# A change to a kernel

A Trainium2 kernel in Tile. Each change is traced through the code before it is run; then its result is given, and at the end why.

## The inputs

From the reference program:

~~~python
D_MODEL = 1024
BATCH = 1
SEQ = 1024
DEPTH = 1
DEC_BATCH = 8
DEC_SEQ = 4
PAST_LEN = 2048
PAGE_SIZE = 128
N_HEADS = 8
N_KV_HEADS = 2
HEAD_DIM = 64
GQA_GROUP = N_HEADS // N_KV_HEADS
ATTN_WIDTH = N_HEADS * HEAD_DIM
KV_WIDTH = N_KV_HEADS * HEAD_DIM
WINDOW = 128
CHUNK = 128
N_GATE_GROUPS = 4
GMLP_WIDTH = D_MODEL - ATTN_WIDTH
GROUP_CH = GMLP_WIDTH // N_GATE_GROUPS
PROJ_WIDTH = ATTN_WIDTH + 2 * KV_WIDTH + 2 * GMLP_WIDTH
D_FF = 2816
RMS_EPS = 1e-6
FFN_RESIDUAL = 0.5
kernel_name = "hymba_gmlp_swa_sink_macaron_step"
_first_inputs = setup_inputs
_narrow_inputs = setup_inputs
~~~

The reference program's inputs, by name, type and shape:

~~~text
x_prompt: float32 [1, 1024, 1024]
x_sample: float32 [8, 4, 1024]
cache_k: float32 [1, 8, 128, 2, 64]
cache_v: float32 [1, 8, 128, 2, 64]
ffn1_norm: float32 [1, 1024]
ffn1_w_gate: float32 [1, 1024, 2816]
ffn1_w_up: float32 [1, 1024, 2816]
ffn1_w_down: float32 [1, 2816, 1024]
mix_norm: float32 [1, 1024]
w_in: float32 [1, 1024, 1792]
attn_sinks: float32 [1, 8]
gmlp_v_norm: float32 [1, 4, 128]
gmlp_w_spatial: float32 [1, 4, 128, 128]
gmlp_b_spatial: float32 [1, 4, 128]
attn_out_norm: float32 [1, 512]
gmlp_out_norm: float32 [1, 512]
w_out: float32 [1, 1024, 1024]
ffn2_norm: float32 [1, 1024]
ffn2_w_gate: float32 [1, 1024, 2816]
ffn2_w_up: float32 [1, 1024, 2816]
ffn2_w_down: float32 [1, 2816, 1024]
final_norm: float32 [1024]
~~~

## The kernel

This version passes the check below.

~~~python
from contextlib import ExitStack
import numpy as np
import concourse.bass as bass
import concourse.tile as tile
from concourse import bacc, mybir
from concourse.bass_utils import run_bass_kernel_spmd
from concourse.masks import make_identity
F32 = mybir.dt.float32
F32R = mybir.dt.float32r
AF = mybir.ActivationFunctionType
ALU = mybir.AluOpType
AX = mybir.AxisListType
PSUM = bass.MemoryType.PSUM
D = 1024
NF = 22
NT = 1056
T = [512, 544]
T0 = [0, 512]
PIECES = [(0, 0, 512), (1, 0, 256), (1, 256, 288)]
HPIECES = [[p for p in PIECES if p[0] == h] for h in range(2)]
GROUPS = [list(range(i, min(i + 4, NF))) for i in range(0, NF, 4)]
NEG = 1.0e30
GELU_A = 0.044715 ** 0.5
GELU_C = 0.7978845608028654
def build(nc, tc, ctx, A):
    dbl = ctx.enter_context(tc.tile_pool(name="dbl", bufs=32))
    wp = ctx.enter_context(tc.tile_pool(name="w", bufs=3))
    cp = ctx.enter_context(tc.tile_pool(name="c", bufs=1))
    tp = ctx.enter_context(tc.tile_pool(name="tmp", bufs=7))
    sp = ctx.enter_context(tc.tile_pool(name="small", bufs=4))
    ps = ctx.enter_context(tc.tile_pool(name="ps", bufs=8, space=PSUM))
    V, S, G, PE = nc.vector, nc.scalar, nc.gpsimd, nc.tensor
    load = nc.sync.dma_start
    def dtile(nm, shape=(128, 2, 544), dt=F32):
        return dbl.tile(list(shape), dt, tag="d", name=nm)
    def tmp(nm, dt=F32):
        return tp.tile([128, 544], dt, tag="tmp", name=nm)
    def pst(nm):
        return ps.tile([128, 512], F32, tag="ps", name=nm)
    def small(nm, n=4, p=128):
        return sp.tile([p, n], F32, tag=f"s_{nm}", name=nm)
    class Quad:
        def __init__(self, nm, n, dt=F32):
            self.t = [dtile(f"{nm}{i}", dt=dt) for i in range(n // 2)]
        def __call__(self, k, o, n):
            return self.t[k // 2][:, k % 2, o:o + n]
    ones = cp.tile([128, 128], F32, name="ones")
    V.memset(ones, 1.0)
    ident = cp.tile([128, 128], F32, name="ident")
    make_identity(nc, ident[:])
    gains = cp.tile([128, 40], F32, name="gains")
    rst = cp.tile([128, NT], F32, name="rst")
    def wload(src, parts=1):
        raw = wp.tile([128, 1024], F32, tag="raw", name="raw")
        hi = wp.tile([128, 1024], F32R, tag="whi", name="whi")
        lo = wp.tile([128, 1024], F32R, tag="wlo", name="wlo")
        n = 1024 // parts
        for i in range(parts):
            c = slice(i * n, (i + 1) * n)
            load(raw[:, c], src[:, c])
            S.copy(hi[:, c], raw[:, c])
            V.tensor_sub(lo[:, c], raw[:, c], hi[:, c].bitcast(F32))
        return hi, lo
    def mm3(p, n, w, xh, xl, ks, o, wcol=lambda k: k * 128):
        last = 3 * len(ks) - 1
        for i, k in enumerate(ks):
            for j, (a, b) in enumerate(((0, xh), (0, xl), (1, xh))):
                c = wcol(k)
                PE.matmul(p[:, :n], lhsT=w[a][:, c:c + 128], rhs=b(k, o, n), start=(3 * i + j == 0), stop=(3 * i + j == last))
    class Prep:
        def __init__(self, X, g0):
            self.X, self.g0 = X, g0
            self.hi, self.lo, self.acc = [None] * 2, [None] * 2, [None] * 2
        def start(self, h):
            self.hi[h] = Quad(f"xh{h}", 8, F32R)
            self.lo[h] = Quad(f"xl{h}", 8, F32R)
        def chunk(self, h, k):
            n = T[h]
            if k == 0:
                self.start(h)
                self.acc[h] = tmp("acc")
            x, hi = self.X[h](k, 0, n), self.hi[h](k, 0, n)
            g = gains[:, self.g0 + k:self.g0 + k + 1]
            S.activation(hi, x, AF.Copy, scale=g)
            V.scalar_tensor_tensor(self.lo[h](k, 0, n), x, g, hi.bitcast(F32), op0=ALU.mult, op1=ALU.subtract)
            squares(self.acc[h], x, n, k == 0)
        def rstd(self, h):
            for hh, o, n in HPIECES[h]:
                p = pst("pn")
                PE.matmul(p[:, :n], lhsT=ones, rhs=self.acc[h][:, o:o + n], start=True, stop=True)
                rsqrt(rst[:, T0[h] + o:T0[h] + o + n], p[:, :n], n, 1.0 / D, 1e-6)
    def squares(acc, x, n, first):
        if first:
            S.activation(acc[:, :n], x, AF.Square)
        else:
            s = tmp("sq")
            S.activation(s[:, :n], x, AF.Square)
            G.tensor_add(acc[:, :n], acc[:, :n], s[:, :n])
    def rsqrt(r, v_in, n, mul, eps):
        v, s = tmp("v"), tmp("s")
        V.tensor_scalar(v[:, :n], v_in, mul, eps, op0=ALU.mult, op1=ALU.add)
        S.activation(s[:, :n], v[:, :n], AF.Sqrt)
        V.reciprocal(r, s[:, :n])
        V.tensor_mul(s[:, :n], r, r)
        V.scalar_tensor_tensor(s[:, :n], s[:, :n], -0.5, v[:, :n], op0=ALU.mult, op1=ALU.mult)
        V.scalar_tensor_tensor(r, s[:, :n], 1.5, r, op0=ALU.add, op1=ALU.mult)
    def rs(h, o, n):
        return rst[:, T0[h] + o:T0[h] + o + n]
    def ffn(X, P, wgu, wd, w0, first, done):
        def gate(f, w, hs):
            for h, o, n in hs:
                p = pst("pg")
                mm3(p, n, w, P.hi[h], P.lo[h], range(8), o)
                first(h)
                r = rs(h, o, n)
                a = tmp("A")
                V.tensor_mul(a[:, :n], p[:, :n], r)
                S.activation(a[:, :n], a[:, :n], AF.Silu)
                V.tensor_mul(a[:, :n], a[:, :n], r)
                As[f, h, o] = a
        def up(f, fi, w, hs):
            for h, o, n in hs:
                p = pst("pu")
                mm3(p, n, w, P.hi[h], P.lo[h], range(8), o)
                a = As.pop((f, h, o))
                V.tensor_mul(a[:, :n], p[:, :n], a[:, :n])
                S.copy(HH[h](fi, o, n), a[:, :n])
                V.tensor_sub(HL[h](fi, o, n), a[:, :n], HH[h](fi, o, n).bitcast(F32))
        As = {}
        for gi, fs in enumerate(GROUPS):
            F = len(fs)
            HH = [Quad("hh", F, F32R) for _ in range(2)]
            HL = [Quad("hl", F, F32R) for _ in range(2)]
            for fi, f in enumerate(fs):
                if f == 0:
                    w1 = wload(wgu[f, 1])
                    for h in range(2):
                        gate(f, w0, HPIECES[h])
                        up(f, fi, w1, HPIECES[h])
                    continue
                gate(f, wload(wgu[f, 0]), PIECES)
                up(f, fi, wload(wgu[f, 1]), PIECES)
            per = 8 // F
            def down(w, d, h, o, n):
                p = pst("pd")
                mm3(p, n, w, HH[h], HL[h], range(F), o, lambda k: (k * per + d % per) * 128)
                x = X[h](d, o, n)
                V.scalar_tensor_tensor(x, p[:, :n], 0.5, x, op0=ALU.mult, op1=ALU.add)
            tiles = [wd[gi, :, t * 1024:(t + 1) * 1024] for t in range(F)]
            if gi + 1 < len(GROUPS):
                for t in range(F):
                    w = wload(tiles[t])
                    for d in range(t * per, (t + 1) * per):
                        for h, o, n in PIECES:
                            down(w, d, h, o, n)
            else:
                ws = [wload(s) for s in tiles]
                for h, o, n in PIECES:
                    for d in range(8):
                        down(ws[d // per], d, h, o, n)
                        if (h, o, n) == HPIECES[h][-1]:
                            done(h, d)
    w0 = wload(A["f1_gu"][0, 0], parts=4)
    load(gains, A["gains"])
    X = [Quad(f"x{h}", 8) for h in range(2)]
    P1 = Prep(X, 0)
    for h in range(2):
        for k in range(8):
            load(X[h](k, 0, T[h]), A["x"][k, :, T0[h]:T0[h] + T[h]])
    for h in range(2):
        for k in range(8):
            P1.chunk(h, k)
    def once(P):
        pending = {0, 1}
        def f(h):
            if h in pending:
                pending.discard(h)
                P.rstd(h)
        return f
    dist = cp.tile([128, 256], F32, name="dist")
    nslope = [-(2.0 ** -(h + 1)) for h in range(8)]
    sinks = cp.tile([128, 8], F32, name="sinks")
    nsinks = cp.tile([128, 8], F32, name="nsinks")
    vn = cp.tile([128, 4, 128], F32, name="vn")
    gate_c = dtile("gate_c", (128, 2, 4, 128))
    bsp, wt = gate_c[:, 0], gate_c[:, 1]
    bss = cp.tile([128, 4, 32], F32, name="bss")
    wts = cp.tile([32, 4, 32], F32, name="wts")
    sinks_s = cp.tile([32, 2], F32, name="sinks_s")
    KT = cp.tile([128, NT], F32, name="KT")
    VT = cp.tile([128, 9, 128], F32, name="VT")
    def mixer_consts():
        load(dist, A["dist"])
        load(sinks, A["sinks"])
        load(vn, A["vn"])
        load(bsp, A["bsp"])
        load(wt, A["wt"])
        load(bss, A["bss"])
        load(wts, A["wts"])
        load(sinks_s[:, 0:1], A["sinks_s"])
        V.tensor_scalar_mul(nsinks, sinks, -1.0)
        V.tensor_scalar_mul(sinks_s[:, 1:2], sinks_s[:, 0:1], -1.0)
        G.affine_select(out=wt, in_=wt, compare_op=ALU.is_ge, fill=0.0, base=0, pattern=[[0, 4], [1, 128]], channel_multiplier=-1)
        w4 = wts.rearrange("p g (b t) -> p g b t", b=8)
        G.affine_select(out=w4, in_=w4, compare_op=ALU.is_ge, fill=0.0, base=0, pattern=[[0, 4], [4, 8], [1, 4]], channel_multiplier=-1)
        G.affine_select(out=w4, in_=w4, compare_op=ALU.is_ge, fill=0.0, base=0, pattern=[[0, 4], [-4, 8], [0, 4]], channel_multiplier=1)
    QT, UT, GNS = [None] * 2, [None] * 2, [None]
    def gelu2(y, p, r, n):
        s = tmp("gs")
        V.tensor_mul(y, p, r)
        S.activation(s[:, :n], y, AF.Square, scale=GELU_A)
        V.scalar_tensor_tensor(s[:, :n], s[:, :n], 1.0, y, op0=ALU.add, op1=ALU.mult)
        S.activation(s[:, :n], s[:, :n], AF.Tanh, scale=GELU_C)
        V.scalar_tensor_tensor(y, s[:, :n], 1.0, y, op0=ALU.add, op1=ALU.mult)
    def proj(P, h, c, first):
        w = wload(A["w_in"][c])
        kind, i = ("k", 0) if c == 0 else ("v", 0) if c == 1 else ("q", c - 2) if c < 6 else ("u", c - 6) if c < 10 else ("g", c - 10)
        y = tmp("pv") if kind in "vg" else None
        for hh, o, n in HPIECES[h]:
            p = pst("pp")
            mm3(p, n, w, P.hi[h], P.lo[h], range(8), o)
            first(h)
            r = rs(h, o, n)
            pp = p[:, :n]
            if kind == "k":
                V.tensor_mul(KT[:, T0[h] + o:T0[h] + o + n], pp, r)
            elif kind == "v":
                V.tensor_mul(y[:, o:o + n], pp, r)
            elif kind == "q":
                V.scalar_tensor_tensor(QT[h](i, o, n), pp, 0.125, r, op0=ALU.mult, op1=ALU.mult)
            elif kind == "u":
                gelu2(UT[h](i, o, n), pp, r, n)
            else:
                gelu2(y[:, o:o + n], pp, r, n)
        if kind == "k" and h == 1:
            p = pst("pt")
            PE.transpose(p[:, 0:128], KT[:, 896:1024], ident)
            PE.transpose(p[:32, 128:256], KT[:, 1024:1056], ident)
            t = tmp("kt")
            S.copy(t[:, :128], p[:, :128])
            S.copy(t[:32, 128:256], p[:32, 128:256])
            load(A["pk"], t[:, :128])
            load(A["skn"], t[:32, 128:256])
        if kind in "vg":
            p = pst("pt")
            for j in range(4):
                PE.transpose(p[:, j * 128:(j + 1) * 128], y[:, j * 128:(j + 1) * 128], ident)
            if h == 1:
                p2 = pst("pt2")
                PE.transpose(p2[:32, :128], y[:, 512:544], ident)
            if kind == "v":
                S.copy(VT[:, 4 * h:4 * h + 4, :], p.rearrange("p (j c) -> p j c", j=4))
                if h == 1:
                    S.copy(VT[:32, 8, :], p2[:32, :128])
                    load(A["pv"], VT[:, 7, :])
                    load(A["svn"], VT[:32, 8, :])
            else:
                spatial(h, i, p, 128, 4, tmp("gn")[:, :512].rearrange("p (j c) -> p j c", j=4), bsp, wt, 0)
                if h == 1:
                    if i == 0:
                        GNS[0] = tmp("gns")[:32, :512].rearrange("p (g c) -> p g c", g=4)
                    spatial(h, i, p2, 32, 1, GNS[0][:, i:i + 1, :], bss, wts, 512)
                    if i == 3:
                        load(A["scv"], GNS[0])
    def spatial(h, g, p, np_, nj, gn, bias, w, o):
        ss, r, t = small("gss"), small("gr"), small("gt")
        junk = tmp("junk")
        for j in range(nj):
            S.activation(junk[:np_, :128], p[:np_, j * 128:(j + 1) * 128], AF.Square, accum_out=ss[:np_, j:j + 1])
        a, b, c = ss[:np_, :nj], r[:np_, :nj], t[:np_, :nj]
        V.tensor_scalar(a, a, 1.0 / 128, 4e-6, op0=ALU.mult, op1=ALU.add)
        V.tensor_scalar(c.bitcast(mybir.dt.int32), a.bitcast(mybir.dt.int32), 1, None, op0=ALU.arith_shift_right)
        V.tensor_scalar(b.bitcast(mybir.dt.int32), c.bitcast(mybir.dt.int32), -1, 0x5F3759DF, op0=ALU.mult, op1=ALU.add)
        for _ in range(4):
            V.tensor_mul(c, b, b)
            V.scalar_tensor_tensor(c, c, -0.5, a, op0=ALU.mult, op1=ALU.mult)
            V.scalar_tensor_tensor(b, c, 1.5, b, op0=ALU.add, op1=ALU.mult)
        for j in range(nj):
            V.scalar_tensor_tensor(gn[:, j, :], p[:np_, j * 128:(j + 1) * 128], r[:np_, j:j + 1], vn[:np_, g, :], op0=ALU.mult, op1=ALU.mult)
        pm = pst("pm")
        for j in range(nj):
            PE.matmul(pm[:, j * np_:(j + 1) * np_], lhsT=gn[:, j, :], rhs=w[:, g, :], start=True, stop=True)
        n = nj * np_
        m = tmp("mix")
        mv = m[:, :n].rearrange("p (j i) -> p j i", j=nj)
        V.tensor_add(mv, pm[:, :n].rearrange("p (j i) -> p j i", j=nj), bias[:, g:g + 1, :].to_broadcast([128, nj, np_]))
        u = UT[h](g, o, n)
        V.scalar_tensor_tensor(u, m[:, :n], 0.5, u, op0=ALU.mult, op1=ALU.mult)
    def attention(b, c):
        h, o = b // 4, 128 * (b % 4)
        nk = 256 if b else 128
        ks = 128 * (b - 1) if b else 0
        rows = slice(64 * c, 64 * c + 64)
        Pt = dtile("P", (128, 4, 256))
        mx, nm, sm = small("mx"), small("nm"), small("sm")
        for j in range(2):
            s = pst("sc")
            for i in range(2):
                g = 2 * j + i
                PE.matmul(s[:, i * 256:i * 256 + nk], lhsT=QT[h](g, o, 128)[rows], rhs=KT[rows, ks:ks + nk], start=True, stop=True)
            for i in range(2):
                g = 2 * j + i
                V.scalar_tensor_tensor(Pt[:, g, :nk], dist[:, 256 - nk:], nslope[4 * c + g], s[:, i * 256:i * 256 + nk], op0=ALU.mult, op1=ALU.add)
        V.tensor_reduce(mx, Pt[:, :, :nk], axis=AX.X, op=ALU.max)
        V.scalar_tensor_tensor(nm, mx, -1.0, nsinks[:, 4 * c:4 * c + 4], op0=ALU.mult, op1=ALU.min)
        for g in range(4):
            S.activation(Pt[:, g, :nk], Pt[:, g, :nk], AF.Exp, bias=nm[:, g:g + 1], accum_out=sm[:, g:g + 1])
        V.tensor_add(mx, nm, sinks[:, 4 * c:4 * c + 4])
        S.activation(mx, mx, AF.Exp)
        V.tensor_add(sm, sm, mx)
        V.reciprocal(sm, sm)
        for g in range(4):
            V.tensor_scalar_mul(Pt[:, g, :nk], Pt[:, g, :nk], sm[:, g:g + 1])
        PT = dtile("PT", (128, 2, 512))
        po = pst("po")
        for kc in range(nk // 128):
            pt = pst("ptr")
            for g in range(4):
                PE.transpose(pt[:, g * 128:(g + 1) * 128], Pt[:, g, kc * 128:(kc + 1) * 128], ident)
            S.copy(PT[:, kc, :], pt)
            PE.matmul(po, lhsT=VT[:, ks // 128 + kc, :], rhs=PT[:, kc, :], start=(kc == 0), stop=(kc == nk // 128 - 1))
        for t in range(2):
            S.copy(QT[h].t[t][rows, :, o:o + 128], po[rows, t * 256:(t + 1) * 256].rearrange("p (g q) -> p g q", g=2))
    def sample_attention():
        ck = dtile("ck", (128, 8, 128))
        cv = dtile("cv", (128, 8, 128))
        load(ck, A["ckT"])
        load(cv, A["cvK"])
        bc = tmp("bc")[:32, :128]
        load(bc, A["sb_c"])
        bn = tmp("bn")[:32, :256].rearrange("p (b k) -> p b k", b=8)
        load(bn, A["sb_n"])
        bd = tmp("bd")[:, :256].rearrange("p (b r) -> p b r", b=8)
        V.memset(bd, 0.0)
        for c in range(2):
            rows = slice(64 * c, 64 * c + 64)
            for g in range(4):
                V.tensor_copy(bd[rows, :, 16 * c + 4 * g:16 * c + 4 * g + 4], QT[1](g, 512, 32)[rows].rearrange("p (b t) -> p b t", b=8))
        Sc = dtile("Sc", (32, 8, 128))
        Sn = tmp("Sn")[:32, :256].rearrange("p (b k) -> p b k", b=8)
        for j in range(2):
            s = pst("ssc")
            for i in range(4):
                PE.matmul(s[:32, i * 128:(i + 1) * 128], lhsT=bd[:, 4 * j + i, :], rhs=ck[:, 4 * j + i, :], start=True, stop=True)
            V.tensor_add(Sc[:, 4 * j:4 * j + 4, :], s[:32].rearrange("p (b k) -> p b k", b=4), bc.unsqueeze(1).to_broadcast([32, 4, 128]))
        s = pst("ssn")
        for b in range(8):
            PE.matmul(s[:32, b * 32:(b + 1) * 32], lhsT=bd[:, b, :], rhs=KT[:, 1024:1056], start=True, stop=True)
        V.tensor_add(Sn, s[:32, :256].rearrange("p (b k) -> p b k", b=8), bn)
        mc, mn, nm, es = (small(x, 8, 32) for x in ("smc", "smn", "snm", "ses"))
        V.tensor_reduce(mc, Sc, axis=AX.X, op=ALU.max)
        V.tensor_reduce(mn, Sn, axis=AX.X, op=ALU.max)
        V.tensor_max(mc, mc, mn)
        V.tensor_scalar(mc, mc, sinks_s[:, 0:1], None, op0=ALU.max)
        V.tensor_sub(Sc, Sc, mc.unsqueeze(2).to_broadcast([32, 8, 128]))
        V.tensor_sub(Sn, Sn, mc.unsqueeze(2).to_broadcast([32, 8, 32]))
        S.activation(Sc, Sc, AF.Exp)
        S.activation(Sn, Sn, AF.Exp)
        S.activation(es, mc, AF.Exp, bias=sinks_s[:, 0:1], scale=-1.0)
        V.tensor_reduce(mn, Sc, axis=AX.X, op=ALU.add)
        V.tensor_reduce(nm, Sn, axis=AX.X, op=ALU.add)
        V.tensor_add(es, es, mn)
        V.tensor_add(es, es, nm)
        V.reciprocal(es, es)
        V.tensor_mul(Sc, Sc, es.unsqueeze(2).to_broadcast([32, 8, 128]))
        V.tensor_mul(Sn, Sn, es.unsqueeze(2).to_broadcast([32, 8, 32]))
        p1 = pst("sp1")
        p2 = pst("sp2")
        for b in range(8):
            PE.transpose(p1[:, b * 32:(b + 1) * 32], Sc[:, b, :], ident[:32, :32])
            PE.transpose(p2[:32, b * 32:(b + 1) * 32], Sn[:, b, :], ident[:32, :32])
        t1, t2 = tmp("spt"), tmp("snt")
        S.copy(t1[:, :256], p1[:, :256])
        S.copy(t2[:32, :256], p2[:32, :256])
        po = pst("spo")
        for b in range(8):
            c = slice(b * 32, (b + 1) * 32)
            PE.matmul(po[:, c], lhsT=cv[:, b, :], rhs=t1[:, c], start=True, stop=False)
            PE.matmul(po[:, c], lhsT=VT[:32, 8, :], rhs=t2[:32, c], start=False, stop=True)
        pv = po[:, :256].rearrange("p (b c g t) -> p c g b t", b=8, c=2, g=4)
        for c in range(2):
            rows = slice(64 * c, 64 * c + 64)
            for g in range(4):
                V.tensor_copy(QT[1](g, 512, 32)[rows].rearrange("p (b t) -> p b t", b=8), pv[rows, c, g])
    def split_out(h, which):
        src, g0 = (QT[h], 16) if which == 0 else (UT[h], 20)
        n = T[h]
        hi, lo = Quad(f"ah{which}", 4, F32R), Quad(f"al{which}", 4, F32R)
        acc = tmp("oacc")
        for k in range(4):
            x, g = src(k, 0, n), gains[:, g0 + k:g0 + k + 1]
            S.activation(hi(k, 0, n), x, AF.Copy, scale=g)
            V.scalar_tensor_tensor(lo(k, 0, n), x, g, hi(k, 0, n).bitcast(F32), op0=ALU.mult, op1=ALU.subtract)
            squares(acc, x, n, k == 0)
        r = tmp("orst")
        for hh, o, m in HPIECES[h]:
            p = pst("pno")
            PE.matmul(p[:, :m], lhsT=ones, rhs=acc[:, o:o + m], start=True, stop=True)
            rsqrt(r[:, o:o + m], p[:, :m], m, 1.0 / 512, 1e-6)
        return hi, lo, r
    def out_proj(h, parts, done):
        for d in range(8):
            w = wload(A["w_out"][d])
            for hh, o, n in HPIECES[h]:
                for which in (1, 0):
                    hi, lo, r = parts[which]
                    p = pst("pw")
                    mm3(p, n, w, hi, lo, range(4), o, lambda k: (4 * which + k) * 128)
                    t = tmp("wo")
                    V.tensor_mul(t[:, :n], p[:, :n], r[:, o:o + n])
                    x = X[h](d, o, n)
                    G.tensor_add(x, x, t[:, :n])
            done(h, d)
    Pm = Prep(X, 8)
    ffn(X, P1, A["f1_gu"], A["f1_d"], w0, once(P1), Pm.chunk)
    mixer_consts()
    pm_first = once(Pm)
    parts = [[None, None], [None, None]]
    QT[0], UT[0] = Quad("q", 4), Quad("u", 4)
    for c in [0, 1, 6, 7, 8, 9, 10, 11, 12, 13, 2, 3, 4, 5]:
        proj(Pm, 0, c, pm_first)
    todo = [(b, c) for b in range(4) for c in range(2)]
    for n, c in enumerate([0, 1, 6, 7, 8, 9, 2, 3, 4, 5, 10, 11, 12, 13]):
        if c == 0:
            parts[0][1] = split_out(0, 1)
        if n < 4:
            attention(*todo.pop(0))
            attention(*todo.pop(0))
        if n == 4:
            parts[0][0] = split_out(0, 0)
        if c == 6:
            UT[1] = Quad("u", 4)
        if c == 2:
            QT[1] = Quad("q", 4)
        proj(Pm, 1, c, pm_first)
        if n >= 10:
            b = 4 + n - 10
            attention(b, 0)
            attention(b, 1)
    sample_attention()
    P2 = Prep(X, 24)
    out_proj(0, parts[0], P2.chunk)
    parts[1][1] = split_out(1, 1)
    parts[1][0] = split_out(1, 0)
    out_proj(1, parts[1], P2.chunk)
    load(A["skc"], A["ck"][:, 4:128, :])
    load(A["svc"], A["cv"][:, 4:128, :])
    w0 = wload(A["f2_gu"][0, 0])
    fin = {}
    def last(h, d):
        n = T[h]
        if d == 0:
            fin[h] = tmp("facc")
        squares(fin[h], X[h](d, 0, n), n, d == 0)
        if d < 7:
            return
        r = tmp("frst")
        for hh, o, m in HPIECES[h]:
            p = pst("pnf")
            PE.matmul(p[:, :m], lhsT=ones, rhs=fin[h][:, o:o + m], start=True, stop=True)
            rsqrt(r[:, o:o + m], p[:, :m], m, 1.0 / D, 1e-6)
        for k in range(8):
            x = X[h](k, 0, n)
            V.scalar_tensor_tensor(x, x, gains[:, 32 + k:33 + k], r[:, :n], op0=ALU.mult, op1=ALU.mult)
            load(A["y"][k, :, T0[h]:T0[h] + n], x)
    ffn(X, P2, A["f2_gu"], A["f2_d"], w0, once(P2), last)
def _heads():
    return np.concatenate([np.arange(64) + 64 * (4 * c + g) for g in range(4) for c in range(2)])
def _ktile(w):
    n = w.shape[1] // 128
    return w.reshape(8, 128, n, 128).transpose(2, 1, 0, 3).reshape(n, 128, 1024)
def _down(w):
    out = np.zeros((len(GROUPS), 128, 4096), np.float32)
    for i, fs in enumerate(GROUPS):
        F = len(fs)
        per = 8 // F
        t = w[fs[0] * 128:(fs[-1] + 1) * 128].reshape(F, 128, F, per * 128)
        out[i, :, :F * 1024] = t.transpose(1, 2, 0, 3).reshape(128, F * 1024)
    return out
def _cols(*vs):
    return np.concatenate([v.reshape(8, 128).T for v in vs], axis=1)
def layout(i):
    i = {k: np.asarray(v) for k, v in i.items()}
    a = {}
    x = np.concatenate([i["x_prompt"].reshape(1024, D), i["x_sample"].reshape(32, D)])
    a["x"] = x.T.reshape(8, 128, NT)
    for n in (1, 2):
        a[f"f{n}_gu"] = np.stack([_ktile(i[f"ffn{n}_w_gate"][0]), _ktile(i[f"ffn{n}_w_up"][0])], axis=1)
        a[f"f{n}_d"] = _down(i[f"ffn{n}_w_down"][0])
    hd = _heads()
    w = i["w_in"][0]
    a["w_in"] = _ktile(np.concatenate([w[:, 512:768], w[:, :512][:, hd], w[:, 768:]], axis=1))
    w = i["w_out"][0]
    a["w_out"] = _ktile(np.concatenate([w[:512][hd], w[512:]]))
    out_norm = np.concatenate([i["attn_out_norm"][0][hd], i["gmlp_out_norm"][0]])
    a["gains"] = _cols(i["ffn1_norm"][0], i["mix_norm"][0], out_norm, i["ffn2_norm"][0], i["final_norm"])
    a["sinks"] = np.tile(i["attn_sinks"][0][None], (128, 1))
    a["sinks_s"] = np.repeat(i["attn_sinks"][0], 4)[:, None]
    a["vn"] = np.tile(i["gmlp_v_norm"][0][None], (128, 1, 1))
    a["bsp"] = np.tile(i["gmlp_b_spatial"][0][None], (128, 1, 1))
    a["bss"] = np.tile(i["gmlp_b_spatial"][0][None, :, :4], (128, 1, 8))
    wt = i["gmlp_w_spatial"][0].transpose(2, 0, 1)
    a["wt"] = wt
    a["wts"] = np.tile(wt[:4, :, :4], (8, 1, 8))
    ck, cv = i["cache_k"].reshape(8, 128, 128), i["cache_v"].reshape(8, 128, 128)
    a["ck"], a["cv"] = ck, cv
    a["ckT"] = ck.transpose(2, 0, 1)
    a["cvK"] = cv.transpose(1, 0, 2)
    q, k = np.arange(128)[:, None], np.arange(256)[None]
    d = 128 + q - k
    a["dist"] = np.where((d >= 0) & (d < 128), d, NEG)
    r, k = np.arange(32)[:, None], np.arange(128)[None]
    d, slope = 128 + r % 4 - k, 2.0 ** -(r // 4 + 1.0)
    a["sb_c"] = np.where(d < 128, -slope * d, -NEG)
    r, b, k = np.arange(32)[:, None, None], np.arange(8)[None, :, None], np.arange(32)[None, None]
    d, slope = r % 4 - k % 4, 2.0 ** -(r // 4 + 1.0)
    a["sb_n"] = np.where((k // 4 == b) & (d >= 0), -slope * d, -NEG)
    return {k: np.ascontiguousarray(v, np.float32) for k, v in a.items()}
OUTS = {"y": (8, 128, NT), "pk": (128, 128), "pv": (128, 128), "skc": (8, 124, 128), "svc": (8, 124, 128),
        "skn": (32, 128), "svn": (32, 128), "scv": (32, 4, 128)}
def program(shapes):
    nc = bacc.Bacc("TRN2", target_bir_lowering=False, num_devices=1)
    aps = {k: nc.dram_tensor(k, s, F32, kind="ExternalInput").ap() for k, s in shapes.items()}
    aps.update({k: nc.dram_tensor(k, s, F32, kind="ExternalOutput").ap() for k, s in OUTS.items()})
    with tile.TileContext(nc) as tc, ExitStack() as ctx:
        build(nc, tc, ctx, aps)
    return nc
def kernel(**inputs):
    arrays = layout(inputs)
    nc = program({k: v.shape for k, v in arrays.items()})
    r = run_bass_kernel_spmd(nc, [arrays], core_ids=[0]).results[0]
    y = np.ascontiguousarray(r["y"].reshape(D, NT).T)
    kv = [np.concatenate([r[f"s{c}c"], r[f"s{c}n"].reshape(8, 4, 128)], axis=1).reshape(1, 8, 128, 2, 64) for c in "kv"]
    return (y[:1024].reshape(1, 1024, D), y[1024:].reshape(8, 4, D),
            r["pk"].reshape(1, 1, 128, 2, 64), r["pv"].reshape(1, 1, 128, 2, 64),
            kv[0], kv[1], r["scv"].reshape(1, 8, 4, 512))
~~~

## The check

Each version is built for the chip and then run in the instruction-level simulator with its race detector on. The run must end, and the outputs must be finite and agree with the reference within bounds. A version can fail by a data race, a semaphore race, a deadlock, NaN or inf, wrong values, a read of memory that it has not written, or a refusal by the build. The simulator fills memory that was never written with NaN and refuses most reads of bytes that still belong to an earlier tile. Tile gives a tile its slot at its first write; tiles of one tag take their slots in the order in which the code first writes them, while other ready work may be reordered; a deadlock over slots is found when the kernel is built.

## Change 1, to the kernel above

~~~diff
--- before.py
+++ after.py
@@ -1,3 +1,4 @@
+from collections import deque
 from contextlib import ExitStack
 import numpy as np
 import concourse.bass as bass
@@ -204,6 +205,21 @@
         w4 = wts.rearrange("p g (b t) -> p g b t", b=8)
         G.affine_select(out=w4, in_=w4, compare_op=ALU.is_ge, fill=0.0, base=0, pattern=[[0, 4], [4, 8], [1, 4]], channel_multiplier=-1)
         G.affine_select(out=w4, in_=w4, compare_op=ALU.is_ge, fill=0.0, base=0, pattern=[[0, 4], [-4, 8], [0, 4]], channel_multiplier=1)
+    pending, active = deque(), deque()
+    def later(gen, alone=False):
+        pending.append((gen, alone))
+    def fill(n, width=2):
+        for _ in range(n):
+            while pending and len(active) < width and not (pending[0][1] and active):
+                active.append(pending.popleft()[0])
+            if not active:
+                return
+            g = active.popleft()
+            if next(g, "end") != "end":
+                active.append(g)
+    def drain():
+        while pending or active:
+            fill(1)
     QT, UT, GNS = [None] * 2, [None] * 2, [None]
     def gelu2(y, p, r, n):
         s = tmp("gs")
@@ -212,9 +228,11 @@
         V.scalar_tensor_tensor(s[:, :n], s[:, :n], 1.0, y, op0=ALU.add, op1=ALU.mult)
         S.activation(s[:, :n], s[:, :n], AF.Tanh, scale=GELU_C)
         V.scalar_tensor_tensor(y, s[:, :n], 1.0, y, op0=ALU.add, op1=ALU.mult)
-    def proj(P, h, c, first):
-        w = wload(A["w_in"][c])
-        kind, i = ("k", 0) if c == 0 else ("v", 0) if c == 1 else ("q", c - 2) if c < 6 else ("u", c - 6) if c < 10 else ("g", c - 10)
+    def proj(P, h, kind, i, w, first, steps, width):
+        if kind == "q" and i == 0:
+            QT[h] = Quad("q", 4)
+        if kind == "u" and i == 0:
+            UT[h] = Quad("u", 4)
         y = tmp("pv") if kind in "vg" else None
         for hh, o, n in HPIECES[h]:
             p = pst("pp")
@@ -232,37 +250,56 @@
                 gelu2(UT[h](i, o, n), pp, r, n)
             else:
                 gelu2(y[:, o:o + n], pp, r, n)
+            fill(steps, width)
         if kind == "k" and h == 1:
-            p = pst("pt")
-            PE.transpose(p[:, 0:128], KT[:, 896:1024], ident)
-            PE.transpose(p[:32, 128:256], KT[:, 1024:1056], ident)
-            t = tmp("kt")
-            S.copy(t[:, :128], p[:, :128])
-            S.copy(t[:32, 128:256], p[:32, 128:256])
-            load(A["pk"], t[:, :128])
-            load(A["skn"], t[:32, 128:256])
-        if kind in "vg":
-            p = pst("pt")
-            for j in range(4):
-                PE.transpose(p[:, j * 128:(j + 1) * 128], y[:, j * 128:(j + 1) * 128], ident)
-            if h == 1:
-                p2 = pst("pt2")
-                PE.transpose(p2[:32, :128], y[:, 512:544], ident)
-            if kind == "v":
-                S.copy(VT[:, 4 * h:4 * h + 4, :], p.rearrange("p (j c) -> p j c", j=4))
-                if h == 1:
-                    S.copy(VT[:32, 8, :], p2[:32, :128])
-                    load(A["pv"], VT[:, 7, :])
-                    load(A["svn"], VT[:32, 8, :])
-            else:
-                spatial(h, i, p, 128, 4, tmp("gn")[:, :512].rearrange("p (j c) -> p j c", j=4), bsp, wt, 0)
-                if h == 1:
-                    if i == 0:
-                        GNS[0] = tmp("gns")[:32, :512].rearrange("p (g c) -> p g c", g=4)
-                    spatial(h, i, p2, 32, 1, GNS[0][:, i:i + 1, :], bss, wts, 512)
-                    if i == 3:
-                        load(A["scv"], GNS[0])
-    def spatial(h, g, p, np_, nj, gn, bias, w, o):
+            later(new_keys())
+        if kind == "v":
+            later(values(h, y))
+        if kind == "g":
+            later(spatial(h, i, y))
+    def new_keys():
+        p = pst("pt")
+        PE.transpose(p[:, 0:128], KT[:, 896:1024], ident)
+        PE.transpose(p[:32, 128:256], KT[:, 1024:1056], ident)
+        t = tmp("kt")
+        S.copy(t[:, :128], p[:, :128])
+        S.copy(t[:32, 128:256], p[:32, 128:256])
+        load(A["pk"], t[:, :128])
+        load(A["skn"], t[:32, 128:256])
+        yield
+    def token_major(h, y):
+        p, p2 = pst("pt"), None
+        for j in range(4):
+            PE.transpose(p[:, j * 128:(j + 1) * 128], y[:, j * 128:(j + 1) * 128], ident)
+        if h == 1:
+            p2 = pst("pt2")
+            PE.transpose(p2[:32, :128], y[:, 512:544], ident)
+        return p, p2
+    def values(h, y):
+        p, p2 = token_major(h, y)
+        S.copy(VT[:, 4 * h:4 * h + 4, :], p.rearrange("p (j c) -> p j c", j=4))
+        if h == 1:
+            S.copy(VT[:32, 8, :], p2[:32, :128])
+            load(A["pv"], VT[:, 7, :])
+            load(A["svn"], VT[:32, 8, :])
+        yield
+    def spatial(h, g, y):
+        p, p2 = token_major(h, y)
+        gn = tmp("gn")[:, :512].rearrange("p (j c) -> p j c", j=4)
+        gate_norm(g, p, 128, 4, gn)
+        if h == 1:
+            if g == 0:
+                GNS[0] = tmp("gns")[:32, :512].rearrange("p (g c) -> p g c", g=4)
+            gns = GNS[0][:, g:g + 1, :]
+            gate_norm(g, p2, 32, 1, gns)
+            if g == 3:
+                load(A["scv"], GNS[0])
+        yield
+        gate_mix(h, g, gn, 128, 4, bsp, wt, 0)
+        if h == 1:
+            gate_mix(h, g, gns, 32, 1, bss, wts, 512)
+        yield
+    def gate_norm(g, p, np_, nj, gn):
         ss, r, t = small("gss"), small("gr"), small("gt")
         junk = tmp("junk")
         for j in range(nj):
@@ -277,6 +314,7 @@
             V.scalar_tensor_tensor(b, c, 1.5, b, op0=ALU.add, op1=ALU.mult)
         for j in range(nj):
             V.scalar_tensor_tensor(gn[:, j, :], p[:np_, j * 128:(j + 1) * 128], r[:np_, j:j + 1], vn[:np_, g, :], op0=ALU.mult, op1=ALU.mult)
+    def gate_mix(h, g, gn, np_, nj, bias, w, o):
         pm = pst("pm")
         for j in range(nj):
             PE.matmul(pm[:, j * np_:(j + 1) * np_], lhsT=gn[:, j, :], rhs=w[:, g, :], start=True, stop=True)
@@ -311,16 +349,20 @@
         V.reciprocal(sm, sm)
         for g in range(4):
             V.tensor_scalar_mul(Pt[:, g, :nk], Pt[:, g, :nk], sm[:, g:g + 1])
+        yield
         PT = dtile("PT", (128, 2, 512))
-        po = pst("po")
         for kc in range(nk // 128):
             pt = pst("ptr")
             for g in range(4):
                 PE.transpose(pt[:, g * 128:(g + 1) * 128], Pt[:, g, kc * 128:(kc + 1) * 128], ident)
             S.copy(PT[:, kc, :], pt)
+        yield
+        po = pst("po")
+        for kc in range(nk // 128):
             PE.matmul(po, lhsT=VT[:, ks // 128 + kc, :], rhs=PT[:, kc, :], start=(kc == 0), stop=(kc == nk // 128 - 1))
         for t in range(2):
             S.copy(QT[h].t[t][rows, :, o:o + 128], po[rows, t * 256:(t + 1) * 256].rearrange("p (g q) -> p g q", g=2))
+        yield
     def sample_attention():
         ck = dtile("ck", (128, 8, 128))
         cv = dtile("cv", (128, 8, 128))
@@ -336,6 +378,7 @@
             rows = slice(64 * c, 64 * c + 64)
             for g in range(4):
                 V.tensor_copy(bd[rows, :, 16 * c + 4 * g:16 * c + 4 * g + 4], QT[1](g, 512, 32)[rows].rearrange("p (b t) -> p b t", b=8))
+        yield
         Sc = dtile("Sc", (32, 8, 128))
         Sn = tmp("Sn")[:32, :256].rearrange("p (b k) -> p b k", b=8)
         for j in range(2):
@@ -364,6 +407,7 @@
         V.reciprocal(es, es)
         V.tensor_mul(Sc, Sc, es.unsqueeze(2).to_broadcast([32, 8, 128]))
         V.tensor_mul(Sn, Sn, es.unsqueeze(2).to_broadcast([32, 8, 32]))
+        yield
         p1 = pst("sp1")
         p2 = pst("sp2")
         for b in range(8):
@@ -372,6 +416,7 @@
         t1, t2 = tmp("spt"), tmp("snt")
         S.copy(t1[:, :256], p1[:, :256])
         S.copy(t2[:32, :256], p2[:32, :256])
+        yield
         po = pst("spo")
         for b in range(8):
             c = slice(b * 32, (b + 1) * 32)
@@ -382,70 +427,71 @@
             rows = slice(64 * c, 64 * c + 64)
             for g in range(4):
                 V.tensor_copy(QT[1](g, 512, 32)[rows].rearrange("p (b t) -> p b t", b=8), pv[rows, c, g])
+        yield
+    parts = [[None, None], [None, None]]
     def split_out(h, which):
         src, g0 = (QT[h], 16) if which == 0 else (UT[h], 20)
         n = T[h]
         hi, lo = Quad(f"ah{which}", 4, F32R), Quad(f"al{which}", 4, F32R)
-        acc = tmp("oacc")
+        acc, r = tmp("oacc"), tmp("orst")
+        parts[h][which] = hi, lo, r
         for k in range(4):
             x, g = src(k, 0, n), gains[:, g0 + k:g0 + k + 1]
             S.activation(hi(k, 0, n), x, AF.Copy, scale=g)
             V.scalar_tensor_tensor(lo(k, 0, n), x, g, hi(k, 0, n).bitcast(F32), op0=ALU.mult, op1=ALU.subtract)
             squares(acc, x, n, k == 0)
-        r = tmp("orst")
+        yield
         for hh, o, m in HPIECES[h]:
             p = pst("pno")
             PE.matmul(p[:, :m], lhsT=ones, rhs=acc[:, o:o + m], start=True, stop=True)
             rsqrt(r[:, o:o + m], p[:, :m], m, 1.0 / 512, 1e-6)
-        return hi, lo, r
-    def out_proj(h, parts, done):
-        for d in range(8):
-            w = wload(A["w_out"][d])
-            for hh, o, n in HPIECES[h]:
-                for which in (1, 0):
-                    hi, lo, r = parts[which]
-                    p = pst("pw")
-                    mm3(p, n, w, hi, lo, range(4), o, lambda k: (4 * which + k) * 128)
-                    t = tmp("wo")
-                    V.tensor_mul(t[:, :n], p[:, :n], r[:, o:o + n])
-                    x = X[h](d, o, n)
-                    G.tensor_add(x, x, t[:, :n])
-            done(h, d)
-    Pm = Prep(X, 8)
+        yield
+    def out_proj(h, d, w, done, steps, width):
+        for hh, o, n in HPIECES[h]:
+            for which in (1, 0):
+                hi, lo, r = parts[h][which]
+                p = pst("pw")
+                mm3(p, n, w, hi, lo, range(4), o, lambda k: (4 * which + k) * 128)
+                t = tmp("wo")
+                V.tensor_mul(t[:, :n], p[:, :n], r[:, o:o + n])
+                x = X[h](d, o, n)
+                G.tensor_add(x, x, t[:, :n])
+                fill(steps, width)
+        done(h, d)
+    Pm, P2 = Prep(X, 8), Prep(X, 24)
     ffn(X, P1, A["f1_gu"], A["f1_d"], w0, once(P1), Pm.chunk)
     mixer_consts()
     pm_first = once(Pm)
-    parts = [[None, None], [None, None]]
-    QT[0], UT[0] = Quad("q", 4), Quad("u", 4)
-    for c in [0, 1, 6, 7, 8, 9, 10, 11, 12, 13, 2, 3, 4, 5]:
-        proj(Pm, 0, c, pm_first)
-    todo = [(b, c) for b in range(4) for c in range(2)]
-    for n, c in enumerate([0, 1, 6, 7, 8, 9, 2, 3, 4, 5, 10, 11, 12, 13]):
-        if c == 0:
-            parts[0][1] = split_out(0, 1)
-        if n < 4:
-            attention(*todo.pop(0))
-            attention(*todo.pop(0))
-        if n == 4:
-            parts[0][0] = split_out(0, 0)
-        if c == 6:
-            UT[1] = Quad("u", 4)
-        if c == 2:
-            QT[1] = Quad("q", 4)
-        proj(Pm, 1, c, pm_first)
-        if n >= 10:
-            b = 4 + n - 10
-            attention(b, 0)
-            attention(b, 1)
-    sample_attention()
-    P2 = Prep(X, 24)
-    out_proj(0, parts[0], P2.chunk)
-    parts[1][1] = split_out(1, 1)
-    parts[1][0] = split_out(1, 0)
-    out_proj(1, parts[1], P2.chunk)
+    kinds = [("k", 0), ("v", 0)] + [(t, i) for t in "qug" for i in range(4)]
+    jobs = [("p", h, kind, i) for h in range(2) for kind, i in kinds] + [("o", h, "", d) for h in range(2) for d in range(8)]
+    jobs.append(("f", 0, "", 0))
+    def weight(t, h, kind, i):
+        if t == "f":
+            return wload(A["f2_gu"][0, 0])
+        return wload(A["w_in"][{"k": 0, "v": 1, "q": 2, "u": 6, "g": 10}[kind] + i] if t == "p" else A["w_out"][i])
+    w = weight(*jobs[0])
+    for job, ahead in zip(jobs, jobs[1:]):
+        wnext = weight(*ahead)
+        t, h, kind, i = job
+        if t == "p":
+            proj(Pm, h, kind, i, w, pm_first, 1, 2)
+            if (kind, i) == ("q", 3):
+                for b in range(4 * h, 4 * h + 4):
+                    for c in range(2):
+                        later(attention(b, c))
+                if h == 1:
+                    later(sample_attention())
+                later(split_out(h, 0), alone=True)
+            if (kind, i) == ("g", 3):
+                later(split_out(h, 1), alone=True)
+        else:
+            if i == 0:
+                drain()
+            out_proj(h, i, w, P2.chunk, 1, 2)
+        w = wnext
+    w0 = w
     load(A["skc"], A["ck"][:, 4:128, :])
     load(A["svc"], A["cv"][:, 4:128, :])
-    w0 = wload(A["f2_gu"][0, 0])
     fin = {}
     def last(h, d):
         n = T[h]
~~~

### Trace

1. The hunks in order, without judgement.
 - `deque` is imported; `pending`, `active`, `later`, `fill` and `drain` form a host-side queue of generators, at most two active.
 - `proj` takes its weight as an argument, creates `QT[h]` and `UT[h]` (tag "d") itself, and calls `fill(steps, width)` after each piece.
 - `new_keys`, `values` and `spatial` become queued generators. The "pv" tile `y` (tag "tmp") is passed into `values` and `spatial`. `spatial` is split into `gate_norm` and `gate_mix`.
 - `attention` and `sample_attention` get yields; `po` (tag "ps") moves after the PT copies.
 - `split_out` becomes a generator and stores `parts[h][which]`; `out_proj` handles one `d`.
 - The main loop runs jobs with one weight in advance (tags "raw", "whi", "wlo", 3 slots) and drains before each h's `out_proj` starts. The pools keep their sizes: "d" 32, "tmp" 7, "ps" 8.

2. Weights: `wnext = weight(*ahead)` is coded before the job that uses `w`. Two sets are live, three slots exist, and the last job in `jobs` is the "f" entry, so `w0 = w` receives `f2_gu[0, 0]`. Inside `ffn`, w0 plus the following load is again two. This closes.

3. Job order in half 0: k, v, q0-3, u0-3, g0-3, one piece each since `HPIECES[0]` has one entry. That gives one `fill(1, 2)` per job. Half 1 has two pieces and therefore two steps per job.

4. Queue, first trips. After v, `values(0, y)` is queued. q0 runs its body and q1 exhausts it. In q2 and q3 nothing is queued. After q3, eight `attention(b, c)` and then `split_out(0, 0)` with `alone=True` are queued. Each attention yields three times, so it costs four `next` calls, the last one only returning "end". Eight of them cost 32 steps, since `fill` spends one step on the ending call too.

5. Can "d" overflow in half 0? X holds 8, Pm hi and lo for both halves 16, `gate_c` 1, QT[0] 2, UT[0] 2: 29. Steps 1 and 2 write two Pt tiles, 31. Step 3 writes the first PT, 32. Its transposes then release the first Pt, so step 4's second PT fits at 32. From step 5 on, PT tiles are released by the po matmuls. It is full but never beyond 32. In half 1 the 8 tiles of Pm's half 0 are gone: 8+8+1+4+4+4 = 29 with two attentions. The later splits come after attention has ended. No blockage is found here.

6. PSUM "ps": the longest holders are `pt` and `pt2` within one generator step, and `po` within another; no PSUM tile crosses a yield, as `p` and `p2` of `spatial` are last read by `gate_norm` before its first yield. Eight slots suffice.

7. Now "tmp". Which tiles live across jobs? `y = tmp("pv")` for kinds v and g, last read by `PE.transpose(... y[...], ident)` in `token_major`, which is only coded when the generator takes its first step. `later(spatial(h, i, y))` merely enqueues; nothing is emitted then. So a pv slot stays occupied until the queue reaches it.

8. Step numbers after q3 of half 0: u0-u3 are steps 1-4 and g0-g3 steps 5-8. The four spatials of half 0 enter behind `split_out(0, 0)`. Four pv tiles are now held. `split_out(0, 1)` follows them, alone.

9. Half 1, k: steps 9-10. Its `first(h)` runs `P.rstd(1)`, with v and s: 4 pv + `Pm.acc[1]` + v + s = 7. It fits, and acc[1] is then released. `new_keys` is queued at the back.

10. Half 1, v: steps 11-12. Another pv, five held. `values(1, y)` is queued behind `split_out(0, 1)`. q0-q3: steps 13-20, no tmp. u0-u3: steps 21-28, each piece takes one "gs": 5+1 = 6, fits.

11. Half 1, g0: pv is the sixth, gs the seventh. It fits; gs is freed after `gelu2`. Steps 29-30 are attention of half 0, without any tmp. `spatial(1, 0, y)` is queued.

12. Half 1, g1: `V.tensor_mul(y, p, r)` writes a pv, the seventh. Next, `S.activation(s[:, :n], y, AF.Square, scale=GELU_A)` is the first write of gs, the eighth. Holders: pv of (0, g0..g3), pv of v1, pv of (1, g0) and pv of (1, g1). Seven slots are all taken.

13. Could one be freed by work reordered ahead of that gs? The oldest pv is freed by the four transposes of `spatial(0, 0)`. Steps 31 and 32 finish the attentions: at step 31 one ends, and at step 32 `not (pending[0][1] and active)` keeps `split_out` out while the second ends. Steps 33-35 are `split_out(0, 0)`, and `spatial(0, 0)` comes at step 36.

14. Those transposes write `pst("pt")`, which in tag "ps" comes after the `pno` tile of `split_out(0, 0)`. `pno` is first written by a matmul reading `acc = tmp("oacc")`, and oacc comes after the blocked gs in tag "tmp". Also the "pp" tiles of g2 precede it, whose reader writes g2's pv, again behind gs. Tiles of one tag are first written in code order, so the transposes cannot overtake. The pv of v1 is later still, and the other two are behind that. (1, g1) is itself waiting for its own gs.

15. So a cycle: gs needs a pv released; the release needs a "ps" tile behind `pno`; `pno` needs oacc; oacc stands behind gs.

16. One of the remaining places: `out_proj(0)` would hold four orst, one P2 acc, one wo and one sq, 7, which fits. Widths, slices and engines of the moved instructions are as before; `po` matmuls still follow the PT copies that they read.

17. Weighing: no operand or hazard fault was found; the "tmp" count of eight in seven slots holds on every schedule, at half 1, g1. A slot cycle of that kind is found when the kernel is built. The forecast is a deadlock.

Verdict before the run: it deadlocks (chance of passing: 4 in 100).

### Result

The version deadlocked.

~~~text
DeadlockException: Deadlock detected!
Tile whi_9370 (needed by I-9373, InstTensorCopy from kernel.py::62) is waiting for a slot of tag 'whi' (without tag= or offset=, a tile's tag is its name) of pool 'w' (bufs=3); all of that tag's slots are held by whi_8088, whi_8214, whi_8301.
Tile raw_9498 (needed by I-9501, InstDMACopy from kernel.py::61) is waiting for a slot of tag 'raw' (without tag= or offset=, a tile's tag is its name) of pool 'w' (bufs=3); all of that tag's slots are held by raw_9369, raw_9412, raw_9455.
Tile gs_8119 (needed by I-8121, InstActivation from kernel.py::227) is waiting for a slot of tag 'tmp' of pool 'tmp' (bufs=7); all of that tag's slots are held by pv_6916, pv_6958, pv_6996, pv_7168, pv_7945, pv_8024, pv_8093.
If the tiles on a line above must be live at the same time, raise bufs= for their tag or give some of them another tag.
  line 576, in kernel: nc = program({k: v.shape for k, v in arrays.items()})
  line 571, in program: with tile.TileContext(nc) as tc, ExitStack() as ctx:
~~~

## Trying a fix

Steps 7 and 12 found this: gs_8119 is the eighth "tmp" tile, and the seven holders are all pv tiles, as listed. The whi and raw lines follow from it. `later(values(h, y))` and `later(spatial(h, i, y))` set it off; their generators must bypass queued attentions and splits.

~~~diff
--- before.py
+++ after.py
@@ -255,7 +255,7 @@
             later(new_keys())
         if kind == "v":
-            later(values(h, y))
+            active.appendleft(values(h, y))
         if kind == "g":
-            later(spatial(h, i, y))
+            active.appendleft(spatial(h, i, y))
     def new_keys():
         p = pst("pt")
~~~

The next `fill` now codes the transposes that free each pv. The tightest "tmp" places are exactly seven: `P.rstd(1)` with three gn, one pv, acc, v and s, then `split_out(1, 1)` and `out_proj(0)`. Spatials keep their order, and splits still wait until `active` is empty. Tag "d" peaks at 32 during the half 0 attentions, and PSUM tiles still cross no yield. The thin margins are the remaining risk; a pass is expected. Chance of passing: 86 in 100.

The patched version passed the check.

The run confirms that the "tmp" cycle is gone and that no second fault shows in the simulator; nothing was run on a chip. The patch cures the fault. It gives up the two-generator limit in `active`, and spatial work displaces attention steps. Neither `appendleft` line was tested alone.

"Steps 7 and 12 found this" needs a correction: step 12 puts the block at half 1's g1, whereas the ids likely fit g2. "must bypass" is one cure, not shown to be the only one.

## Why change 1 failed

The deciding rules are stated with the check: tiles of one tag are first written in code order, and slot deadlocks are found at build. Each attention takes four `next` calls, so 32 fill steps pass by the end of half 1's g1, and `values` and `spatial` of that time are still queued.

By the id spacing, the blocked gs is likely that of g2's first piece, and half 0's g0 pv is already free. The next pv to free is likely that of half 0's g1. Its `pt` follows `pno` in tag "ps"; `pno` reads `oacc`, which follows gs in tag "tmp". That closes the cycle.

The original `proj` transposed `y` in the same job, which protected these lines.

On a chip. The build stops while the instructions are being ordered, so no program exists and nothing reaches a chip.

The trace in hindsight. The forecast of a deadlock was right, and steps 7 and 15 name the mechanism. Besides step 12, three steps misplace it.

Step 13, "Steps 33-35 are `split_out(0, 0)`, and `spatial(0, 0)` comes at step 36": `alone` bars a start beside active work, not later joiners. Spatial joins at step 33 and runs at step 34.

Step 14, "the transposes cannot overtake": that `pt` precedes `pno`, so they can, likely freeing half 0's g0 pv for g1's gs.

Step 17, "at half 1, g1": the message's ids likely fit g2.

The patched version passed with the "tmp", "d" and "ps" pools at their old sizes.

To carry over. When a change defers a tile's last reader into a queue, count the tiles waiting there, with the tag's other live tiles, against the tag's slots. Then check whether the releasing instruction sits behind a later tile of the same tag, directly or through tiles of another tag, running the queue's admission rule by hand.
